# A change to a kernel

A Trainium2 kernel in raw Bass. Each change is traced through the code before it is run; then its result is given, and at the end why.

## The inputs

From the reference program:

~~~python
D_MODEL = 1024
BATCH = 1
SEQ = 1024
DEPTH = 1
DEC_BATCH = 1
DEC_SEQ = 256
PAST_LEN = 128
GRID_W = 64
PLE_DIM = 256
D_FF = 4 * D_MODEL
NORM_EPS = 1e-6
DN_QK_HEADS = 4
DN_V_HEADS = 8
DN_DK = 128
DN_DV = 128
DN_CHUNK = 64
DN_CONV = 5
DN_QKV_W = 2 * DN_QK_HEADS * DN_DK + DN_V_HEADS * DN_DV
DN_Z_W = DN_V_HEADS * DN_DV
ATT_HEADS = 8
ATT_KV_HEADS = 2
ATT_GROUP = ATT_HEADS // ATT_KV_HEADS
HEAD_DIM = 128
Q_BLOCK = 128
ROPE_THETA = 10000.0
IN_SPLITS = (DN_QKV_W, DN_Z_W, 2 * DN_V_HEADS, 2 * DN_V_HEADS,
             ATT_HEADS * HEAD_DIM, ATT_KV_HEADS * HEAD_DIM, ATT_KV_HEADS * HEAD_DIM,
             D_MODEL, D_MODEL)
IN_COLS = sum(IN_SPLITS)
kernel_name = "hybrid_gdn_axial_gqa_encoder"
_drawn_inputs = setup_inputs
def setup_inputs(seed: int = 0) -> dict:
    key = jax.random.key(seed)
    ks = jax.random.split(key, 22)
    f32 = jnp.float32
    def nrm(k, shape, scale):
        return jax.random.normal(k, shape, f32) * scale
    def gain(k, shape):
        return 1.0 + 0.02 * jax.random.normal(k, shape, f32)
    dt = jnp.exp(jax.random.uniform(ks[8], (DEPTH, 2, DN_V_HEADS), f32, math.log(1e-3), math.log(1e-1)))
    return {
        "x_prompt": nrm(ks[0], (BATCH, SEQ, D_MODEL), 1.0),
        "x_sample": nrm(ks[1], (DEC_BATCH, DEC_SEQ, D_MODEL), 1.0),
        "p_prompt": nrm(ks[2], (DEPTH, BATCH, SEQ, PLE_DIM), 1.0),
        "p_sample": nrm(ks[3], (DEPTH, DEC_BATCH, DEC_SEQ, PLE_DIM), 1.0),
        "norm_mix": gain(ks[4], (DEPTH, D_MODEL)),
        "w_in": nrm(ks[5], (DEPTH, D_MODEL, IN_COLS), D_MODEL ** -0.5),
        "dn_conv_w": nrm(ks[6], (DEPTH, DN_CONV, DN_QKV_W), DN_CONV ** -0.5),
        "dn_a_log": jnp.log(jax.random.uniform(ks[7], (DEPTH, 2, DN_V_HEADS), f32, 1.0, 16.0)),
        "dn_dt_bias": jnp.log(jnp.expm1(dt)),
        "dn_out_norm": gain(ks[9], (DEPTH, DN_DV)),
        "w_dn_branch": nrm(ks[10], (DEPTH, DN_Z_W, D_MODEL), DN_Z_W ** -0.5),
        "q_norm": gain(ks[11], (DEPTH, HEAD_DIM)),
        "k_norm": gain(ks[12], (DEPTH, HEAD_DIM)),
        "w_attn_branch": nrm(ks[13], (DEPTH, ATT_HEADS * HEAD_DIM, D_MODEL), (ATT_HEADS * HEAD_DIM) ** -0.5),
        "w_o": nrm(ks[14], (DEPTH, D_MODEL, D_MODEL), D_MODEL ** -0.5),
        "norm_mlp": gain(ks[15], (DEPTH, D_MODEL)),
        "w_up": nrm(ks[16], (DEPTH, D_MODEL, D_FF), D_MODEL ** -0.5),
        "w_down": nrm(ks[17], (DEPTH, D_FF, D_MODEL), D_FF ** -0.5),
        "norm_ple": gain(ks[18], (DEPTH, D_MODEL)),
        "w_ple_gate": nrm(ks[19], (DEPTH, D_MODEL, D_MODEL), D_MODEL ** -0.5),
        "w_ple": nrm(ks[20], (DEPTH, PLE_DIM, D_MODEL), PLE_DIM ** -0.5),
    }
def setup_inputs(seed=0):
    import zlib
    import numpy as np
    out = dict(_drawn_inputs(seed))
    spreads = {}
    factors = {'norm_mix': 5.61,
     'dn_out_norm': 8.0,
     'q_norm': 8.0,
     'k_norm': 8.0,
     'norm_mlp': 15.102,
     'norm_ple': 200.0,
     'w_ple_gate': 25.608,
     'p_prompt': 8.0,
     'p_sample': 8.0,
     'w_ple': 8.0}
    for name, (base, spread) in spreads.items():
        noise = np.random.default_rng([zlib.crc32(name.encode()), seed]).standard_normal(out[name].shape)
        drawn = base * np.exp(spread * noise) if base else spread * noise
        out[name] = __import__('jax').numpy.asarray(drawn.astype(out[name].dtype))
    for name, factor in factors.items():
        out[name] = (out[name] * factor).astype(out[name].dtype)
    return out
~~~

## The kernel

This version passes the check below. Parts that the changes do not touch are left out, as marked.

~~~python
from contextlib import ExitStack
import concourse.bass as bass
import numpy as np
from concourse import mybir
F32 = mybir.dt.float32
F32R = mybir.dt.float32r
ALU = mybir.AluOpType
ACT = mybir.ActivationFunctionType
AX_X = mybir.AxisListType.X
P = 128
D_MODEL = 1024
KT = D_MODEL // P
SEQ, DEC_SEQ = 1024, 256
TOK = SEQ + DEC_SEQ
NT = TOK // P
NT_P = SEQ // P
# ... lines 17 to 19 left out
QKH, VH, DK = 4, 8, 128
CONV = 5
PAD = CONV // 2
CH = 64
# ... lines 24 to 27 left out
AH, AKV = 8, 2
GRID_W = 64
ROPE_THETA = 10000.0
ATT_SCALE = float(P) ** -0.5
# ... lines 32 to 38 left out
CHUNKS = [(0, 512), (512, 1024), (1024, TOK)]
# ... lines 40 to 42 left out
PC_MLP = PC_MIX + KT
PC_PLE = PC_MLP + KT
PC_DN = PC_PLE + KT
# ... lines 46 to 50 left out
    same = (i[:, None] // CH) == (i[None, :] // CH)
    row, col = i[:, None], i[None, :]
# ... lines 53 to 62 left out
    half = P // 2
# ... lines 64 to 84 left out
        self.psum = ctx.enter_context(nc.psum_tensor("psum", [P, 8 * 512], F32))
        self.ps = [self.psum[:, 512 * i:512 * (i + 1)] for i in range(8)]
# ... lines 87 to 94 left out
    def sems(self, name, n=2):
        return [self.sem(f"{name}{i}") for i in range(n)]
def sb(nc, ctx, name, shape, dt=F32):
    return ctx.enter_context(nc.sbuf_tensor(name, shape, dt))
def acc_chunk(core, slot, c):
    n0, n1 = CHUNKS[c]
# ... lines 101 to 110 left out
    def load(self, e, J, src):
        if J >= 2:
            e.wait_ge(self.split, J - 1)
        e.dma_start(self.stage[:, J % 2, :].rearrange("p (k c) -> p k c", k=src.shape[1]), src).then_inc(self.landed[J % 2], 16)
    def high(self, e, J, out=None):
        src = self.stage[:, J % 2, :]
        e.wait_ge(self.landed[J % 2], 16 * (J // 2) + 16)
        if out is not None:
            src = src.rearrange("p (k c) -> p k c", k=out.shape[1])
        e.activation(self.hi[:, J % 2, :] if out is None else out, src, ACT.Copy).then_inc(self.high_done, 1)
    def low(self, e, J, hi=None, lo=None):
        src = self.stage[:, J % 2, :]
        e.wait_ge(self.high_done, J + 1)
        if hi is None:
            hi, lo = self.hi[:, J % 2, :], self.lo[:, J % 2, :]
        else:
            src = src.rearrange("p (k c) -> p k c", k=hi.shape[1])
        e.tensor_tensor(lo, src, hi.bitcast(F32), ALU.subtract).then_inc(self.split, 1)
# ... lines 129 to 133 left out
        core.sem(n) for n in ("const_landed", "rows_landed", "gain_landed", "params_ready", "params_taken"))
    x_landed, h_stored = core.sems("x_landed", NT), core.sems("h_stored")
    S = type("Sems", (), {n: core.sem(n) for n in ("squared", "rooted", "inverse", "normed", "raw_full", "norm_full", "raw_first", "raw_second", "hi_done", "lo_done", "eps_ready")})
# ... lines 137 to 146 left out
        own = lambda t: slice(t * P, (t + 1) * P)
# ... lines 148 to 275 left out
    at = {}
# ... lines 277 to 323 left out
    d_qkT, d_qk, d_v, d_av, d_z, d_gate, d_atqk, d_rows, d_decay, d_at, d_aqk, d_u = dst
# ... lines 325 to 329 left out
    S = type("Sems", (), {n: core.sem(n) for n in names})
    acc_free, aux_free, qk_stored, turn_stored, out_stored, swapped, rope_stored, dc_landed, dc_stored = (
        core.sems(n) for n in ("acc_free", "aux_free", "qk_stored", "turn_stored", "out_stored", "swapped", "rope_stored", "dc_landed", "dc_stored"))
    par = ct["par"]
    aux = lambda u: core.ps[6 + u % 2]
    half = lambda h: slice(CH * h, CH * h + CH)
# ... lines 336 to 358 left out
        y, sq, r = big("y"), big("sq"), big("r")
# ... lines 360 to 878 left out
def load_state_inputs(e, it, bufs, src, signal):
    qT, k, v, decay, aqk, _ = bufs
# ... lines 881 to 884 left out
        for ins in (e.dma_start(k[:, d].rearrange("p g c -> p (g c)"), d_k[tok, :]),
                    e.dma_start(v[:, d].rearrange("p n c -> p (n c)"), d_v[tok, :]),
                    e.dma_start(qT[:, d], d_qT[:, :, tok].rearrange("g p t -> p g t")),
                    e.dma_start(decay[:, d].rearrange("p n t -> p (n t)"), d_decay[d, i].rearrange("n t -> (n t)").partition_broadcast(P)),
                    e.dma_start(aqk[:, d].rearrange("p n t -> p (n t)"), d_aqk[i, d])):
            ins.then_inc(signal, 16)
def load_state_inverses(e, it, u_b, d_u, signal):
    for d in range(2):
        i = it if d == 0 else NT - 1 - it
        for h in range(2):
            own = slice(CH * h, CH * h + CH)
            e.dma_start(u_b[own, d, :, own], d_u[d, i, :, own, :].rearrange("n s t -> s n t")).then_inc(signal, 16)
def phase_delta(core, cols, first, src, dst, at_src):
# ... lines 898 to 922 stand in the diff
        def tile_at(it, d):
            return it if d == 0 else NT - 1 - it
        def half_at(step, d):
            return step if d == 0 else 1 - step
        def inputs_of(e, n):
            turn = n // QKH // DEPTH + (n // QKH % DEPTH > 0)
            if turn > 0:
                e.wait_ge(landed[n // QKH % DEPTH], 16 * LOADS * turn)
        with nc.Block() as block:
            @block.sync
            def _(e):
                def load(it):
                    z = it % DEPTH
                    if it >= DEPTH:
                        e.wait_ge(updated[1], QKH * (it - DEPTH + 1))
                    load_state_inputs(e, it, (qT[z], k[z], v[z], decay[z], aqk[z], None), src, landed[z])
                    if it < DEPTH:
                        e.wait_ge(S.zeroed, it)
                    load_state_inverses(e, it, u_b[z], d_u, landed[z])
# ... lines 942 to 948 left out
                for n in range(UNITS):
                    it, g = divmod(n, QKH)
# ... lines 951 to 962 left out
            def _(e):
                def values_free(n, step):
                    if step == 1 and n >= 1:
                        e.wait_ge(o_out[0], n + 1)
                    elif step == 0 and n == 2:
# ... lines 968 to 981 stand in the diff
                    elif n >= QKH:
# ... lines 983 to 1004 stand in the diff
                    inputs_of(e, n)
                    if n >= 1:
                        e.wait_ge(S.w_out, n)
                    for c in range(4):
# ... lines 1009 to 1036 stand in the diff
                    e.wait_ge(s_full[step], n + 1)
                    ends = step == 1 and it + 1 in (NT - NT_P, NT_P)
                    for c in range(4):
                        d, hd = divmod(c, 2)
                        last_tok = CH * half_at(step, d) + (CH - 1 if d == 0 else 0)
                        if ends and it + 1 == (NT_P if d == 0 else NT - NT_P):
                            ins = e.memset(state[:, g, c, :], 0.0)
                        else:
                            ins = e.scalar_tensor_tensor(state[:, g, c, :], state[:, g, c, :], decay[it % DEPTH][:, d, 2 * g + hd, last_tok:last_tok + 1],
# ... lines 1046 to 1062 left out
            def _(e):
                def w_out(n):
                    e.wait_ge(S.w_full, n + 1)
                    if n >= RING:
# ... lines 1067 to 1074 stand in the diff
                        h = half(1 - half_at(step, d))
# ... lines 1076 to 1086 stand in the diff
            def _(e):
                for n in range(UNITS):
                    it, g = divmod(n, QKH)
# ... lines 1090 to 1096 stand in the diff
                        col = lambda kind: cols[:, tile_at(it, d), kind, d * VH + 2 * g:d * VH + 2 * g + 2].unsqueeze(2).to_broadcast([P, 2, P])
# ... lines 1098 to 1104 stand in the diff
                                              decay[z][:, d, 2 * g:2 * g + 2, :], ALU.mult)
                    ins.then_inc(S.scaled, 1)
    return q_in, k_in, v_in
def phase_attention(core, ct, first, d_q, d_k, d_v, x_hi, x_lo, ring, w):
    nc = core.nc
    names = ("scores_full", "max_done", "bias_done", "probs_ready", "inv_done", "scaled", "turned", "first_out", "second_out",
# ... lines 1111 to 1131 stand in the diff
                def load_keys(kv):
                    for part in range(2):
                        e.dma_start(kT[kv][:, part, :].bitcast(F32), d_k[kv, part]).then_inc(k_landed[kv], 16)
# ... lines 1135 to 1138 left out
                for kv in range(1, AKV):
                    load_keys(kv)
                    load_values(kv)
                for J in range(2):
# ... lines 1143 to 1187 stand in the diff
                for n in range(TILES):
                    if n + 2 < TILES:
                        score(n + 2)
                    turn_probs(n)
                    if n >= 1:
                        values(n - 1)
                values(TILES - 1)
# ... lines 1195 to 1220 stand in the diff
                        tile_max(n + 1)
                    scale(n)
# ... lines 1223 to 1250 stand in the diff
                        exps(n + 1)
# ... lines 1252 to 1259 stand in the diff
LAST = GROUPS - 1
def tile_attn(j):
# ... lines 1262 to 1291 left out
        return tile_down(LAST, 4 * (J - W_GATE + 2) + 3)
    return tile_gate(J - W_GATE if J < W_GATE + 2 else J - W_GATE - 2)
# ... lines 1294 to 1308 stand in the diff
    gain_dn, gain_mlp, gain_ple = par[:, PC_DN:PC_DN + 1], par[:, PC_MLP:PC_MLP + KT], par[:, PC_PLE:PC_PLE + KT]
    def acc_is_full(e, a):
        e.wait_ge(S.acc_full, a + 1)
    def slot_used(e, J):
        before = J - 4 if J in (W_GATE + 4, W_GATE + 5) else J - 2
        if before >= 0:
            acc_is_full(e, last_tile_of(before))
    def aux_is_free(e, u):
        if u >= 2:
            e.wait_ge(aux_free[u % 2], u // 2)
    with ExitStack() as c2:
# ... lines 1320 to 1327 stand in the diff
        with ExitStack() as c3:
            M = sb(nc, c3, "tail_merged", [P, KT, TOK])
        mids = [sb(nc, c2, "tail_mid_" + part, [P, 2, 2, TOK], F32R) for part in ("hi", "lo")]
        mid_hi = lambda turn, s: mids[0][:, turn, s, :]
# ... lines 1332 to 1338 left out
        with nc.Block() as block:
            @block.sync
            def _(e):
                def gate_load(i):
                    if i >= 2:
                        e.wait_ge(S.acc_free, i - 1)
                    src = d_gate[KT + i] if i < KT else d_gate[i - KT]
# ... lines 1346 to 1356 left out
                weight(3)
                for i in range(2 * KT):
# ... lines 1359 to 1365 stand in the diff
                            else:
                                acc_is_full(e, tile_attn(KT - 1))
                            e.dma_start(x_lo[:, k, :].bitcast(F32), d_og[k]).then_inc(x_landed[k], 16)
# ... lines 1369 to 1383 left out
                    store(j)
                for s in range(2):
# ... lines 1386 to 1411 stand in the diff
                    if j >= 2:
                        e.wait_ge(S.h_summed, j - 1)
                    e.tensor_tensor(tmp[:, :], tmp[:, :], gbuf[:, j % 2, :], ALU.add).then_inc(S.h_summed, 1)
# ... lines 1415 to 1420 left out
            def _(e):
# ... lines 1422 to 1467 left out
                def down(g):
                    e.wait_ge(S.mid_done, 2 * g + 2)
                    for o in range(KT):
                        tile(tile_down(g, o), weight_down(g, o // 4), 2, slice(o % 4 * P, o % 4 * P + P), lambda k: mid_hi(g % 2, k), lambda k: mid_lo(g % 2, k))
                        if g == LAST and o < 6:
# ... lines 1473 to 1477 left out
                            for i in range(CHUNKS[c][0] // P, CHUNKS[c][1] // P):
                                at = i * P - CHUNKS[c][0]
# ... lines 1480 to 1486 left out
                def turn(j, chunks):
                    e.wait_ge(S.y_done, j + 1)
                    for c in chunks:
                        n0, n1 = CHUNKS[c]
# ... lines 1491 to 1495 left out
                for j in range(KT):
# ... lines 1497 to 1507 left out
                    if j >= 1:
                        turn(j - 1, (2,))
                turn(KT - 1, range(3))
            @block.scalar
            def _(e):
# ... lines 1513 to 1527 stand in the diff
                    e.activation(ss[:, i % 2, :], ss[:, i % 2, :], ACT.Exp, scale=-0.5).then_inc(S.rooted, 1)
                def part_gated(k):
                    e.wait_ge(x_landed[k], 16)
                    e.activation(x_hi[:, k, :], x_lo[:, k, :].bitcast(F32), ACT.Copy).then_inc(S.x_hi_done, 1)
# ... lines 1532 to 1540 left out
                def part_h(k):
                    x_free(2, k)
                    e.wait_ge(S.acc_free, tile_o(k) + 1)
                    e.activation(x_hi[:, k, :], hT[:, k, :], ACT.Copy, scale=gain_mlp[:, k:k + 1]).then_inc(S.x_hi_done, 1)
                def square_h(j):
                    e.wait_ge(S.acc_free, tile_o(j) + 1)
                    if j >= 3:
# ... lines 1548 to 1554 stand in the diff
                        e.activation(tmp[:, n0:n1], aux(u)[:, 0:n1 - n0], ACT.Ln, bias=ct["eps"][:, 0:1], scale=1.0 / D_MODEL).then_inc(aux_free[u % 2], 1)
# ... lines 1556 to 1561 stand in the diff
                    for i in range(NT):
                        if step == turn_step(i) - 5:
# ... lines 1564 to 1606 left out
                for o in range(KT):
# ... lines 1608 to 1613 left out
                    if o < 6:
                        k, c = divmod(o, 3)
                        n0, n1 = CHUNKS[c]
# ... lines 1617 to 1625 left out
                def take_turned(j, chunks):
                    if j >= 2 and 0 in chunks:
                        e.wait_ge(stored[j % 2], 32 * (j // 2))
                    for c in chunks:
                        n0, n1 = CHUNKS[c]
# ... lines 1631 to 1644 left out
            def _(e):
# ... lines 1646 to 1651 left out
                def sum_heads(i):
# ... lines 1653 to 1655 left out
                    e.tensor_reduce(ss[:, i % 2, :], by_head(sq), AX_X, ALU.add).then_inc(S.summed, 1)
                def scale_heads(i):
                    e.wait_ge(S.rooted, i + 1)
                    e.tensor_tensor(by_head(a[i % 3]), by_head(a[i % 3]), ss[:, i % 2, :].unsqueeze(2).to_broadcast([P, VH, P]), ALU.mult).then_inc(S.o_scaled, 1)
# ... lines 1660 to 1666 stand in the diff
                    if gain is None:
                        e.tensor_tensor(x_lo[:, k, :], src, hi, ALU.subtract).then_inc(S.x_ready, 1)
                    else:
                        e.scalar_tensor_tensor(x_lo[:, k, :], src, gain[:, k:k + 1], hi, ALU.mult, ALU.subtract).then_inc(S.x_ready, 1)
# ... lines 1671 to 1739 left out
                for o in range(KT):
# ... lines 1741 to 1743 left out
                    if o < 6:
                        k, c = divmod(o, 3)
                        n0, n1 = CHUNKS[c]
# ... lines 1747 to 1753 left out
                for half in range(2):
                    n0, n1 = 512 * half, 512 * half + 512
# ... lines 1756 to 1772 left out
def build(nc, io, out_prompt, out_sample, scratch):
    with ExitStack() as ctx:
        core = Core(nc, ctx, scratch)
        tri = sb(nc, ctx, "tri", [P, 6, P])
        par = sb(nc, ctx, "par", [P, P])
        eps, warm = sb(nc, ctx, "eps", [P, 1]), sb(nc, ctx, "warm", [P, 1])
        ctx_m = ctx.enter_context(ExitStack())
        cols = sb(nc, ctx_m, "cols", [P, NT, 4, 2 * VH])
        ct = {"tri": tri, "ident": tri[:, 0, :], "ones": tri[:, 1, :], "par": par, "eps": eps, "warm": warm}
        d_qkT, d_qk = scratch("dn_qkT", [2 * QKH, P, TOK]), scratch("dn_qk", [TOK, 2 * QKH * DK])
        d_v = scratch("dn_v", [TOK, VH * DK])
        d_z, d_gate = scratch("z_silu", [VH, P, TOK]), scratch("gates", [2 * KT, P, TOK])
# ... lines 1785 to 1789 left out
        d_on = scratch("dn_o", [2, TOK, VH * P])
        d_og, d_hT = scratch("dn_gated", [VH, P, TOK]), scratch("h_rows", [P, KT, TOK])
# ... lines 1792 to 1804 left out
        first = phase_delta(core, cols, first, state_src, d_on, (d_atqk[0:AH], d_atqk[AH:], tok_major(d_av)))
# ... lines 1806 to 1826 left out
            x_hi = sb(nc, ctx_b, "x_hi", [P, KT, TOK], F32R)
            x_lo = sb(nc, ctx_b, "x_lo", [P, KT, TOK], F32R)
# ... lines 1829 to 1838 left out
def kernel(**inputs):
# ... lines 1840 to 1843 left out
    for name, a in list(inputs.items()) + list(constants().items()):
        a = np.ascontiguousarray(a)
        arrays[f"in_{name}_dram"] = a
        io[name] = nc.dram_tensor(f"in_{name}_dram", a.shape, mybir.dt.from_np(a.dtype), kind="ExternalInput").ap()
# ... lines 1848 to 1851 left out
~~~

## The check

Each version is built for the chip and then run in the instruction-level simulator with its race detector on. The run must end, and the outputs must be finite and agree with the reference within bounds. A version can fail by a data race, a semaphore race, a deadlock, NaN or inf, wrong values, a read of memory that it has not written, or a refusal by the build. The simulator fills memory that was never written with NaN and refuses most reads of bytes that still belong to an earlier tile.

## Change 1, to the kernel above

~~~diff
--- before.py
+++ after.py
@@ -898,25 +898,27 @@
     nc = core.nc
     d_u = src[4]
     UNITS, LOADS, RING, OUTS, DEPTH = NT * QKH, 14, 4, 3, 3
-    names = ("zeroed", "scaled", "w_full", "w_out", "at_landed")
+    names = ("zeroed", "scaled", "w_full", "w_out", "u_full", "u_out", "at_landed")
     S = type("Sems", (), {n: core.sem(n) for n in names})
-    vn_full, vnew_ready, s_full, updated, o_out = (core.sems(n) for n in ("vn_full", "vnew_ready", "s_full", "updated", "o_out"))
+    vn_full, vnew_ready, s_full, updated, o_full, o_out = (core.sems(n) for n in ("vn_full", "vnew_ready", "s_full", "updated", "o_full", "o_out"))
     landed, stored = core.sems("in_landed", DEPTH), core.sems("stored", OUTS)
     with ExitStack() as c2:
         t = lambda name, n, shape: sb(nc, c2, "st_" + name, [P, n] + shape)
         late = [state_inputs(nc, c2, f"st_in{z}") for z in range(1, DEPTH)]
-        vb, kd, qw = t("vb", RING, [4, P]), t("kd", RING, [4, P]), t("qw", RING, [4, 2, P])
+        vb, knb = t("vb", 2, [4, P]), t("knb", 2, [4, P])
+        kd, qw = t("kd", RING, [4, P]), t("qw", RING, [4, 2, P])
         state_inputs(nc, c2, "st_in0")
         qT, k, v, decay, aqk, u_b = (list(x) for x in zip(*([first] + late)))
-        knb = t("knb", 2, [4, P])
+        us = t("us", RING, [4, P])
         vnew, state, ob = t("vnew", 2, [2, P]), t("state", QKH, [4, P]), t("ob", OUTS, [4, P])
         q_in, k_in = sb(nc, c2, "at_q_in", [P, 2, 2, TOK], F32R), sb(nc, c2, "at_kT0", [P, 2, TOK], F32R)
         v_in = sb(nc, c2, "at_v0", [P, NT, P])
         half = lambda h: slice(CH * h, CH * h + CH)
         own_d = lambda d: slice(2 * d, 2 * d + 2)
-        ps_w = core.ps[0].rearrange("p (c t) -> p c t", c=4)
-        ps_s = [[core.ps[3 + 2 * s + d][:, 0:2 * P].rearrange("p (h t) -> p h t", h=2) for d in range(2)] for s in range(2)]
-        values = [core.ps[i].rearrange("p (c v) -> p c v", c=4) for i in (1, 2, 7)]
+        by_chain = lambda bank: bank.rearrange("p (c t) -> p c t", c=4)
+        ps_w, ps_u = by_chain(core.ps[0]), by_chain(core.ps[5])
+        ps_s = [[by_chain(core.ps[3 + d])[:, own_d(s), :] for d in range(2)] for s in range(2)]
+        values = [by_chain(core.ps[i]) for i in (1, 2, 7)]
         def ps_vo(n, step):
             turn = 2 * n + 2 if step else max(2 * n - 1, 0)
             return values[turn % 3]
@@ -968,14 +970,9 @@
                         e.wait_ge(o_out[0], 1)
                     elif step == 0 and n >= 3:
                         e.wait_ge(o_out[1], n - 2)
-                def new_values(n, step):
-                    it, g = divmod(n, QKH)
+                def from_state(n, step):
+                    g = n % QKH
                     values_free(n, step)
-                    for hd in range(2):
-                        for d in range(2):
-                            h = half(half_at(step, d))
-                            e.matmul(ps_vo(n, step)[h, 2 * d + hd, :], u_b[it % DEPTH][:, d, 2 * g + hd, h], vb[:, n % RING, 2 * d + hd, :],
-                                     start=(hd == 0), stop=False, skip_group_check=True)
                     e.wait_ge(S.w_out, n + 1)
                     if step == 1:
                         e.wait_ge(updated[0], n + 1)
@@ -983,22 +980,25 @@
                         e.wait_ge(updated[1], n - QKH + 1)
                     for c in range(4):
                         ins = e.matmul(ps_vo(n, step)[:, c, :], qw[:, n % RING, c, half_at(step, c // 2), :], state[:, g, c, :],
-                                       start=False, stop=False, skip_group_check=True)
+                                       start=(c == 0), stop=False, skip_group_check=True)
                     ins.then_inc(vn_full[step], 1)
-                def from_values(n, step):
-                    it, g = divmod(n, QKH)
+                def to_state(n, step):
                     e.wait_ge(vnew_ready[step], n + 1)
                     if n >= 1:
                         e.wait_ge(updated[step], n)
                     for hd in range(2):
                         for d in range(2):
-                            i = half_at(step, d)
-                            e.matmul(ps_vo(n, step)[half(1 - i), 2 * d + hd, :], aqk[it % DEPTH][half(i), d, 2 * g + hd, :], vnew[half(i), step, hd, :],
-                                     start=False, stop=True, skip_group_check=True)
-                        for d in range(2):
                             h = half(half_at(step, d))
                             ins = e.matmul(ps_s[step][d][:, hd, :], kd[h, n % RING, 2 * d + hd, :], vnew[h, step, hd, :], start=True, stop=True)
                     ins.then_inc(s_full[step], 1)
+                def to_output(n, step):
+                    it, g = divmod(n, QKH)
+                    for hd in range(2):
+                        for d in range(2):
+                            i = half_at(step, d)
+                            ins = e.matmul(ps_vo(n, step)[half(1 - i), 2 * d + hd, :], aqk[it % DEPTH][half(i), d, 2 * g + hd, :], vnew[half(i), step, hd, :],
+                                           start=False, stop=True, skip_group_check=True)
+                    ins.then_inc(o_full[step], 1)
                 def w_rows(n):
                     it, g = divmod(n, QKH)
                     e.wait_ge(S.scaled, n + 1)
@@ -1009,28 +1009,40 @@
                         d, hd = divmod(c, 2)
                         ins = e.matmul(ps_w[:, c, :], knb[:, n % 2, c, :], u_b[it % DEPTH][:, d, 2 * g + hd, :], start=True, stop=True)
                     ins.then_inc(S.w_full, 1)
+                    if n >= 1:
+                        e.wait_ge(S.u_out, n)
+                    for c in range(4):
+                        d, hd = divmod(c, 2)
+                        ins = e.matmul(ps_u[:, c, :], u_b[it % DEPTH][:, d, 2 * g + hd, :], vb[:, n % 2, c, :], start=True, stop=True)
+                    ins.then_inc(S.u_full, 1)
                 e.wait_ge(S.zeroed, 1)
                 w_rows(0)
                 for n in range(UNITS + 1):
                     if n < UNITS:
-                        new_values(n, 0)
+                        from_state(n, 0)
                     if n >= 1:
-                        new_values(n - 1, 1)
-                    if n < UNITS:
-                        from_values(n, 0)
+                        from_state(n - 1, 1)
                     if n + 1 < UNITS:
                         w_rows(n + 1)
+                    if n < UNITS:
+                        to_state(n, 0)
                     if n >= 1:
-                        from_values(n - 1, 1)
+                        to_state(n - 1, 1)
+                    if n < UNITS:
+                        to_output(n, 0)
+                    if n >= 1:
+                        to_output(n - 1, 1)
             @block.vector
             def _(e):
                 def take_values(n, step):
                     e.wait_ge(vn_full[step], n + 1)
+                    if step == 0:
+                        e.wait_ge(S.u_out, n + 1)
                     if n >= 1:
-                        e.wait_ge(s_full[step], n)
+                        e.wait_ge(o_full[step], n)
                     for d in range(2):
                         h = half(half_at(step, d))
-                        ins = e.tensor_copy(vnew[h, step], ps_vo(n, step)[h, own_d(d), :])
+                        ins = e.tensor_tensor(vnew[h, step], ps_vo(n, step)[h, own_d(d), :], us[h, n % RING, own_d(d), :], ALU.add)
                     ins.then_inc(vnew_ready[step], 1)
                 def update(n, step):
                     it, g = divmod(n, QKH)
@@ -1067,8 +1079,13 @@
                         e.wait_ge(vn_full[1], n - RING + 1)
                     out = qw[:, n % RING].rearrange("p c b (q t) -> p c (b q) t", t=CH)[:, :, 0:4:3, :]
                     e.activation(out, ps_w.rearrange("p c (h t) -> p c h t", t=CH), ACT.Copy).then_inc(S.w_out, 1)
+                def u_out(n):
+                    e.wait_ge(S.u_full, n + 1)
+                    if n >= RING:
+                        e.wait_ge(vnew_ready[1], n - RING + 1)
+                    e.activation(us[:, n % RING], ps_u, ACT.Copy).then_inc(S.u_out, 1)
                 def output(n, step):
-                    e.wait_ge(s_full[step], n + 1)
+                    e.wait_ge(o_full[step], n + 1)
                     if step == 0 and n >= OUTS:
                         e.wait_ge(stored[n % OUTS], 64 * (n // OUTS))
                     for d in range(2):
@@ -1076,11 +1093,13 @@
                         ins = e.activation(ob[h, n % OUTS, own_d(d), :], ps_vo(n, step)[h, own_d(d), :], ACT.Copy)
                     ins.then_inc(o_out[step], 1)
                 w_out(0)
+                u_out(0)
                 for n in range(UNITS + 1):
+                    if n + 1 < UNITS:
+                        w_out(n + 1)
+                        u_out(n + 1)
                     if n < UNITS:
                         output(n, 0)
-                    if n + 1 < UNITS:
-                        w_out(n + 1)
                     if n >= 1:
                         output(n - 1, 1)
             @block.gpsimd
@@ -1090,7 +1109,7 @@
                     z = it % DEPTH
                     inputs_of(e, n)
                     if n >= 2:
-                        e.wait_ge(S.w_full, n - 1)
+                        e.wait_ge(S.u_full, n - 1)
                     if n >= RING:
                         e.wait_ge(s_full[1], n - RING + 1)
                     for d in range(2):
@@ -1098,7 +1117,7 @@
                         keys = k[z][:, d, g:g + 1, :].to_broadcast([P, 2, P])
                         own = slice(2 * d, 2 * d + 2)
                         e.tensor_tensor(knb[:, n % 2, own, :], keys, col(2), ALU.mult)
-                        e.tensor_tensor(vb[:, n % RING, own, :], v[z][:, d, 2 * g:2 * g + 2, :], col(1), ALU.mult)
+                        e.tensor_tensor(vb[:, n % 2, own, :], v[z][:, d, 2 * g:2 * g + 2, :], col(1), ALU.mult)
                         e.tensor_tensor(kd[:, n % RING, own, :], keys, col(3), ALU.mult)
                         qd = qw[:, n % RING, own].rearrange("p c b t -> p c (b t)")[:, :, CH:CH + P]
                         ins = e.tensor_tensor(qd, qT[z][:, d, g:g + 1, :].to_broadcast([P, 2, P]),
@@ -1111,21 +1130,29 @@
              "o_full", "o_high", "o_out")
     S = type("Sems", (), {n: core.sem(n) for n in names})
     q_landed, k_landed, v_landed = core.sems("q_landed"), core.sems("k_landed", AKV), core.sems("v_landed", AKV)
-    GROUP, TILES = AH // AKV, AH * NT
+    GROUP, PER_HEAD = AH // AKV, NT_P + 1
+    TILES = AH * PER_HEAD
     with ExitStack() as c2:
         q, first_k, first_v = first
         later_k, later_v = sb(nc, c2, "at_kT1", [P, 2, TOK], F32R), sb(nc, c2, "at_v1", [P, NT, P])
         kT, v = (first_k, later_k), (first_v, later_v)
         pr = sb(nc, c2, "at_probs", [P, 2, SEQ])
         pT = sb(nc, c2, "at_probsT", [P, 2, SEQ])
-        st = sb(nc, c2, "at_stats", [P, 2, 3])
+        st = sb(nc, c2, "at_stats", [P, 2, 3, NT - NT_P])
         score_at = lambda n: core.psum[:, 1024 * (n % 2):1024 * (n % 2) + 1024]
         turn = core.psum[:, 2048:3072]
-        out_at = lambda n: core.ps[6 + n % 2][:, 0:P]
+        def queries(n):
+            i = n % PER_HEAD
+            return (i, 1) if i < NT_P else (NT_P, NT - NT_P)
         def keys(n):
-            return (0, NT_P) if n % NT < NT_P else (NT_P, NT - NT_P)
+            return (0, NT_P) if n % PER_HEAD < NT_P else (NT_P, NT - NT_P)
+        def width(n):
+            return queries(n)[1] * keys(n)[1] * P
         def seconds(n):
-            return n // NT * NT_P + min(n % NT, NT_P)
+            return n // PER_HEAD * NT_P + n % PER_HEAD
+        out_at = lambda n: core.ps[6 + n % 2][:, 0:queries(n)[1] * P]
+        own_x = lambda n: slice(queries(n)[0] * P, sum(queries(n)) * P)
+        by_query = lambda ap, n: ap.rearrange("p (q s) -> p q s", q=queries(n)[1])
         with nc.Block() as block:
             @block.sync
             def _(e):
@@ -1143,45 +1170,50 @@
                     ring.load(e, J, w(J))
                 for h in range(AH):
                     if h + 2 < AH:
-                        e.wait_ge(S.scores_full, NT * h + NT)
+                        e.wait_ge(S.scores_full, PER_HEAD * h + PER_HEAD)
                         load_queries(h + 2)
             @block.tensor
             def _(e):
                 def score(n):
-                    h, i = divmod(n, NT)
+                    h, i = divmod(n, PER_HEAD)
                     if i == 0 and h >= 2:
                         e.wait_ge(q_landed[h % 2], 16 * (h // 2))
                         if h == GROUP:
                             e.wait_ge(k_landed[1], 32)
                     if n >= 2:
                         e.wait_ge(S.probs_ready, n - 1)
-                    first, count = keys(n)
-                    for b in range(0, count * P, 512):
-                        w = min(512, count * P - b)
-                        for m, (x, y) in enumerate(((0, 0), (0, 1), (1, 0))):
-                            ins = e.matmul(score_at(n)[:, b:b + w], q[:, h % 2, x, i * P:(i + 1) * P], kT[h // GROUP][:, y, first * P + b:first * P + b + w],
-                                           start=(m == 0), stop=(m == 2))
+                    (first, count), (first_q, count_q) = keys(n), queries(n)
+                    for a in range(count_q):
+                        own_q = slice((first_q + a) * P, (first_q + a + 1) * P)
+                        for b in range(0, count * P, 512):
+                            w = min(512, count * P - b)
+                            to = a * count * P + b
+                            for m, (x, y) in enumerate(((0, 0), (0, 1), (1, 0))):
+                                ins = e.matmul(score_at(n)[:, to:to + w], q[:, h % 2, x, own_q], kT[h // GROUP][:, y, first * P + b:first * P + b + w],
+                                               start=(m == 0), stop=(m == 2))
                     ins.then_inc(S.scores_full, 1)
                 def turn_probs(n):
                     e.wait_ge(S.scaled, n + 1)
                     if n >= 1:
                         e.wait_ge(S.first_out, n)
                         e.wait_ge(S.second_out, seconds(n))
-                    for j in range(keys(n)[1]):
+                    for j in range(width(n) // P):
                         ins = e.transpose(turn[:, j * P:(j + 1) * P], pr[:, n % 2, j * P:(j + 1) * P], ct["ident"])
                     ins.then_inc(S.turned, 1)
                 def values(n):
-                    h = n // NT
+                    h = n // PER_HEAD
                     first, count = keys(n)
-                    if n == GROUP * NT:
+                    if n == GROUP * PER_HEAD:
                         e.wait_ge(v_landed[1], 16)
                     if n >= 2:
                         e.wait_ge(S.o_out, n - 1)
                     e.wait_ge(S.first_out, n + 1)
-                    for j in range(count):
-                        if j == 4:
-                            e.wait_ge(S.second_out, seconds(n) + 1)
-                        ins = e.matmul(out_at(n), v[h // GROUP][:, first + j, :], pT[:, n % 2, j * P:(j + 1) * P], start=(j == 0), stop=(j == count - 1))
+                    for a in range(queries(n)[1]):
+                        for j in range(count):
+                            if j == 4:
+                                e.wait_ge(S.second_out, seconds(n) + 1)
+                            at = (a * count + j) * P
+                            ins = e.matmul(out_at(n)[:, a * P:(a + 1) * P], v[h // GROUP][:, first + j, :], pT[:, n % 2, at:at + P], start=(j == 0), stop=(j == count - 1))
                     ins.then_inc(S.o_full, 1)
                 score(0)
                 score(1)
@@ -1195,26 +1227,28 @@
             @block.vector
             def _(e):
                 def tile_max(n):
-                    sl, cols = n % 2, keys(n)[1] * P
+                    sl, n_q = n % 2, queries(n)[1]
                     e.wait_ge(S.scores_full, n + 1)
-                    e.tensor_reduce(st[:, sl, 0:1], score_at(n)[:, 0:cols], AX_X, ALU.max).then_inc(S.max_done, 1)
+                    e.tensor_reduce(st[:, sl, 0, 0:n_q], by_query(score_at(n)[:, 0:width(n)], n), AX_X, ALU.max).then_inc(S.max_done, 1)
                     e.wait_ge(S.max_done, n + 1)
-                    e.tensor_scalar(st[:, sl, 1:2], st[:, sl, 0:1], -ATT_SCALE, None, ALU.mult).then_inc(S.bias_done, 1)
+                    e.tensor_scalar(st[:, sl, 1, 0:n_q], st[:, sl, 0, 0:n_q], -ATT_SCALE, None, ALU.mult).then_inc(S.bias_done, 1)
                 def scale(n):
-                    sl, cols = n % 2, keys(n)[1] * P
+                    sl, n_q, cols = n % 2, queries(n)[1], width(n)
                     e.wait_ge(S.probs_ready, n + 1)
-                    e.reciprocal(st[:, sl, 2:3], st[:, sl, 2:3]).then_inc(S.inv_done, 1)
+                    e.reciprocal(st[:, sl, 2, 0:n_q], st[:, sl, 2, 0:n_q]).then_inc(S.inv_done, 1)
                     e.wait_ge(S.inv_done, n + 1)
-                    e.tensor_scalar(pr[:, sl, 0:cols], pr[:, sl, 0:cols], st[:, sl, 2:3], None, ALU.mult).then_inc(S.scaled, 1)
+                    if n_q == 1:
+                        e.tensor_scalar(pr[:, sl, 0:cols], pr[:, sl, 0:cols], st[:, sl, 2, 0:1], None, ALU.mult).then_inc(S.scaled, 1)
+                    else:
+                        tiles = by_query(pr[:, sl, 0:cols], n)
+                        e.tensor_tensor(tiles, tiles, st[:, sl, 2, 0:n_q].unsqueeze(2).to_broadcast([P, n_q, cols // n_q]), ALU.mult).then_inc(S.scaled, 1)
                 def take_first(n):
-                    cols = min(512, keys(n)[1] * P)
                     e.wait_ge(S.turned, n + 1)
-                    e.tensor_copy(pT[:, n % 2, 0:cols], turn[:, 0:cols]).then_inc(S.first_out, 1)
+                    e.tensor_copy(pT[:, n % 2, 0:512], turn[:, 0:512]).then_inc(S.first_out, 1)
                 def take_low(n):
-                    h, i = divmod(n, NT)
-                    own = slice(i * P, i * P + P)
+                    h = n // PER_HEAD
                     e.wait_ge(S.o_high, n + 1)
-                    e.tensor_tensor(x_lo[:, h, own], out_at(n), x_hi[:, h, own].bitcast(F32), ALU.subtract).then_inc(S.o_out, 1)
+                    e.tensor_tensor(x_lo[:, h, own_x(n)], out_at(n), x_hi[:, h, own_x(n)].bitcast(F32), ALU.subtract).then_inc(S.o_out, 1)
                 tile_max(0)
                 for n in range(TILES):
                     if n + 1 < TILES:
@@ -1223,28 +1257,31 @@
                     if n >= 3:
                         take_low(n - 3)
                     take_first(n)
-                    if n in (2 * NT + 1, 2 * NT + 2):
-                        ring.low(e, n - 2 * NT - 1)
+                    if n in (2 * PER_HEAD + 1, 2 * PER_HEAD + 2):
+                        ring.low(e, n - 2 * PER_HEAD - 1)
                 for n in range(TILES - 3, TILES):
                     take_low(n)
             @block.scalar
             def _(e):
                 def exps(n):
-                    sl, cols = n % 2, keys(n)[1] * P
+                    sl, n_q = n % 2, queries(n)[1]
+                    cols = width(n) // n_q
                     e.wait_ge(S.bias_done, n + 1)
                     if n >= 2:
                         e.wait_ge(S.turned, n - 1)
-                    e.activation(pr[:, sl, 0:cols], score_at(n)[:, 0:cols], ACT.Exp, bias=st[:, sl, 1:2], scale=ATT_SCALE,
-                                 accum_out=st[:, sl, 2:3]).then_inc(S.probs_ready, 1)
+                    for a in range(n_q):
+                        own_a = slice(a * cols, (a + 1) * cols)
+                        ins = e.activation(pr[:, sl, own_a], score_at(n)[:, own_a], ACT.Exp, bias=st[:, sl, 1, a:a + 1], scale=ATT_SCALE,
+                                           accum_out=st[:, sl, 2, a:a + 1])
+                    ins.then_inc(S.probs_ready, 1)
                 def take_second(n):
-                    cols = keys(n)[1] * P
-                    if cols > 512:
+                    if width(n) > 512:
                         e.wait_ge(S.turned, n + 1)
-                        e.activation(pT[:, n % 2, 512:cols], turn[:, 512:cols], ACT.Copy).then_inc(S.second_out, 1)
+                        e.activation(pT[:, n % 2, 512:width(n)], turn[:, 512:width(n)], ACT.Copy).then_inc(S.second_out, 1)
                 def take_out(n):
-                    h, i = divmod(n, NT)
+                    h = n // PER_HEAD
                     e.wait_ge(S.o_full, n + 1)
-                    e.activation(x_hi[:, h, i * P:(i + 1) * P], out_at(n), ACT.Copy).then_inc(S.o_high, 1)
+                    e.activation(x_hi[:, h, own_x(n)], out_at(n), ACT.Copy).then_inc(S.o_high, 1)
                 exps(0)
                 for n in range(TILES):
                     if n + 1 < TILES:
@@ -1252,8 +1289,8 @@
                     take_second(n)
                     if n >= 2:
                         take_out(n - 2)
-                    if n in (2 * NT, 2 * NT + 1):
-                        ring.high(e, n - 2 * NT)
+                    if n in (2 * PER_HEAD, 2 * PER_HEAD + 1):
+                        ring.high(e, n - 2 * PER_HEAD)
                 take_out(TILES - 2)
                 take_out(TILES - 1)
 GROUPS = D_FF // (2 * P)
@@ -1294,15 +1331,15 @@
 def phase_tail(core, ct, ring, x_hi, x_lo, d_hT, d_on, d_z, d_og, d_gate, w, p_in, outs):
     nc = core.nc
     names = ("acc_full", "acc_free", "x_used", "x_hi_done", "x_ready", "aux_full", "added", "squared", "summed", "logged", "rooted",
-             "o_scaled", "o_stored", "merged_done", "h_squared", "h_summed", "inverse_done", "mid_squared",
+             "o_scaled", "merged_done", "h_squared", "h_summed", "inverse_done", "mid_squared",
              "mid_hi_done", "mid_done", "p_hi_done", "gate_done", "y_done")
     S = type("Sems", (), {n: core.sem(n) for n in names})
-    aux_free, gate_landed, o_landed, x_landed, h_landed, p_landed, stored = (
-        core.sems(n, c) for n, c in (("aux_free", 2), ("gate_landed", 2), ("o_landed", 3), ("x_landed", KT), ("h_landed", KT),
+    aux_free, gate_landed, o_landed, o_stored, x_landed, h_landed, p_landed, stored = (
+        core.sems(n, c) for n, c in (("aux_free", 2), ("gate_landed", 2), ("o_landed", 3), ("o_stored", 2), ("x_landed", KT), ("h_landed", KT),
                                      ("p_landed", 2), ("stored", 2)))
     AUX_NORM, AUX_P, AUX_NORM2, AUX_OUT = 2 * NT, 2 * NT + 3, 2 * NT + 9, 2 * NT + 12
     HEADS = VH // 2
-    TURN_AT, TURN_EVERY, ATTN_STEPS = 8, 5, KT * (KT - 1) + 1
+    TURN_AT, TURN_EVERY, ATTN_STEPS = 10, 5, KT * (KT - 1) + 2
     turn_step = lambda i: TURN_AT + TURN_EVERY * i
     aux = lambda u: core.ps[6 + u % 2]
     par = ct["par"]
@@ -1320,8 +1357,7 @@
         hT = sb(nc, c2, "tail_h", [P, KT, TOK])
         gbuf, tmp, pin = sb(nc, c2, "tail_g", [P, 2, TOK]), sb(nc, c2, "tail_t", [P, TOK]), sb(nc, c2, "tail_p", [P, TOK])
         rows_room = hT[:, :, :].rearrange("p k t -> p (k t)")
-        a, b, z = ([rows_room[:, D_MODEL * (3 * i + n):D_MODEL * (3 * i + n + 1)] for n in range(3)] for i in range(3))
-        sq = rows_room[:, 9 * D_MODEL:10 * D_MODEL]
+        a, b, z, (sq,) = ([rows_room[:, D_MODEL * n:D_MODEL * (n + 1)] for n in range(n0, n1)] for n0, n1 in ((0, 3), (3, 5), (5, 9), (9, 10)))
         ss = sb(nc, c2, "tail_s", [P, 2, VH])
         by_head = lambda ap: ap.rearrange("p (h c) -> p h c", c=P)
         own = lambda i: slice(i * P, (i + 1) * P)
@@ -1359,7 +1395,8 @@
                     if i >= 2:
                         gate_load(i)
                     if i == KT - 1:
-                        e.wait_ge(S.o_stored, 16 * NT)
+                        for p in range(2):
+                            e.wait_ge(o_stored[p], 16 * (NT // 2))
                         for k in range(KT):
                             if k < KT - 1:
                                 e.wait_ge(S.x_used, k + 1)
@@ -1386,26 +1423,35 @@
                     e.wait_ge(stored[s], 16 * KT)
             @block.gpsimd
             def _(e):
-                def load(i):
-                    for src, dst in ((d_on[0, own(i), :], a[i % 3]), (d_on[1, own(i), :], b[i % 3]),
-                                     (d_z[:, :, own(i)].rearrange("n p t -> p n t"), by_head(z[i % 3]))):
-                        e.dma_start(dst, src).then_inc(o_landed[i % 3], 16)
+                def load(i, dst, src):
+                    e.dma_start(dst, src).then_inc(o_landed[i % 3], 16)
+                def load_first(i):
+                    load(i, a[i % 3], d_on[0, own(i), :])
+                def load_second(i):
+                    load(i, b[i % 2], d_on[1, own(i), :])
+                def load_z(i):
+                    load(i, by_head(z[i % 4]), d_z[:, :, own(i)].rearrange("n p t -> p n t"))
                 def store_gated(i):
                     for part in range(2):
                         e.wait_ge(aux_free[part], i + 1)
-                    e.dma_start(d_og[:, :, own(i)].rearrange("n p t -> p n t"), by_head(b[i % 3])).then_inc(S.o_stored, 16)
-                    e.wait_ge(S.o_stored, 16 * i + 16)
-                load(0)
-                load(1)
+                    e.dma_start(d_og[:, :, own(i)].rearrange("n p t -> p n t"), by_head(z[i % 4])).then_inc(o_stored[i % 2], 16)
+                for i in range(2):
+                    load_first(i)
+                    load_second(i)
+                    load_z(i)
                 for i in range(NT):
-                    if i == 1:
-                        load(2)
                     e.wait_ge(o_landed[i % 3], 48 * (i // 3) + 48)
-                    e.tensor_tensor(a[i % 3], a[i % 3], b[i % 3], ALU.add).then_inc(S.added, 1)
+                    e.tensor_tensor(a[i % 3], a[i % 3], b[i % 2], ALU.add).then_inc(S.added, 1)
+                    if i + 2 < NT:
+                        e.wait_ge(S.added, i + 1)
+                        load_second(i + 2)
                     if i >= 1:
                         store_gated(i - 1)
-                        if i + 2 < NT:
-                            load(i + 2)
+                    if i + 2 < NT:
+                        load_first(i + 2)
+                        if i >= 2:
+                            e.wait_ge(o_stored[i % 2], 16 * (i // 2))
+                        load_z(i + 2)
                 store_gated(NT - 1)
                 for j in range(1, KT):
                     e.wait_ge(S.h_squared, j + 1)
@@ -1513,15 +1559,12 @@
                 def weight(J):
                     slot_used(e, J)
                     ring.high(e, J)
-                def load_log_table():
-                    e.activation(ct["warm"][:, :], ct["eps"][:, :], ACT.Ln)
                 def square_heads(i):
                     e.wait_ge(S.added, i + 1)
                     if i >= 1:
                         e.wait_ge(S.summed, i)
                     e.activation(sq, a[i % 3], ACT.Square).then_inc(S.squared, 1)
                 def root_heads(i):
-                    load_log_table()
                     e.wait_ge(S.summed, i + 1)
                     e.activation(ss[:, i % 2, :], ss[:, i % 2, :], ACT.Ln, bias=ct["eps"][:, 0:1], scale=1.0 / P).then_inc(S.logged, 1)
                     e.wait_ge(S.logged, i + 1)
@@ -1548,7 +1591,6 @@
                         e.wait_ge(S.h_summed, j - 2)
                     e.activation(tmp[:, :] if j == 0 else gbuf[:, j % 2, :], hT[:, j, :], ACT.Square).then_inc(S.h_squared, 1)
                 def roots(u0):
-                    load_log_table()
                     for c, (n0, n1) in enumerate(CHUNKS):
                         u = u0 + c
                         e.wait_ge(S.aux_full, u + 1)
@@ -1556,6 +1598,7 @@
                     for u in (u0 + 1, u0 + 2):
                         e.wait_ge(aux_free[u % 2], u // 2 + 1)
                     e.activation(tmp[:, :], tmp[:, :], ACT.Exp, scale=-0.5).then_inc(S.inverse_done, 1)
+                e.preload_act_table_set("natural_log_exp_and_others")
                 for step in range(ATTN_STEPS):
                     if step >= KT and step % KT == 0:
                         weight(tile_attn(step // KT - 1) + 2)
@@ -1660,7 +1703,7 @@
                 def gate_heads(i, part):
                     u, cols = 2 * i + part, slice(HEADS * P * part, HEADS * P * (part + 1))
                     e.wait_ge(S.aux_full, u + 1)
-                    e.scalar_tensor_tensor(b[i % 3][:, cols], aux(u), gain_dn, z[i % 3][:, cols], ALU.mult, ALU.mult).then_inc(aux_free[u % 2], 1)
+                    e.scalar_tensor_tensor(z[i % 4][:, cols], aux(u), gain_dn, z[i % 4][:, cols], ALU.mult, ALU.mult).then_inc(aux_free[u % 2], 1)
                 def part(phase, k, src, gain=None):
                     e.wait_ge(S.x_hi_done, KT * phase + k + 1)
                     hi = x_hi[:, k, :].bitcast(F32)
~~~

### Trace

1. Hunks in order.
- Delta set-up: adds `u_full`, `u_out`, `o_full`; `vb` goes from 4 slots to 2; `knb` moves ahead of `st_in0`; `us` (4 slots) is new. PSUM: `ps_w` bank 0, `ps_u` bank 5, `ps_s` banks 3 and 4 with the steps in column halves, values in banks 1, 2, 7.
- Delta PE: `new_values` becomes `from_state`; `from_values` splits into `to_state` and `to_output`; `w_rows` also makes u.
- Delta Vector, Scalar, Pool: copy becomes add; `u_out` is new; outputs wait on `o_full`; Pool waits on `u_full`.
- Attention: 9 tiles per head, the last with two query tiles; `st` gains an axis.
- Tail: `a`, `b`, `z`, `sq` get 3, 2, 4, 1 slots; `o_stored` becomes two semaphores; turns begin at 10; one table preload replaces the warm activations.

2. Delta addresses and space. `st_in0` is allocated without its result being used, while `first` supplies the buffers, so its offset matters. Before it stood `vb` 8 + `kd` 8 + `qw` 16 = 32 KiB; now `vb` 4 + `knb` 4 + 8 + 16 = 32 KiB. The offset holds. Behind it 4 KiB of `knb` become 8 KiB of `us`. From the uses, one input set is qT 4096 + k 4096 + v 8192 + decay 8192 + aqk 4096 + u_b 8192 = 36864 bytes; three make 110592. Add 32768 + us 8192 + vnew 2048 + state 8192 + ob 6144 + q_in 20480 + k_in 10240 + v_in 5120 = 203776. With tri 3072, par 512, cols 2560 and two small tiles the sum is about 209928, against 212992 (the Trainium skill's SBUF page gives about 208 KiB usable). It fits on printed allocations.

3. u arithmetic. `u_b` is zeroed off its diagonal blocks, as the full-width w matmul already needs, so the full product with `vb` gives u in both halves. `from_state` starts with c=0, which clears the bank's bits; c=1..3 overwrite their own columns. `to_output` adds into the other half with bits set. `take_values` adds `us[h]` to the PSUM half h: one PSUM input, one SBUF input, equal partitions, shape [64,2,128]. Values agree with the former accumulation.

4. Slot reuse. Pool at n waits `u_full >= n-1`, so unit n-2 is finished with `vb` and `knb`. `u_out(n)` at n>=4 waits `vnew_ready[1] >= n-3`, so unit n-4 has been taken. Step 0 waits `u_out >= n+1`; step 1 of that unit comes later on Vector. `vnew` rewrite waits `o_full[step] >= n`, after both its PE readers. Value banks: (2,0) turn 3 reuses (0,0) under `o_out[0] >= 1`; (3,0) turn 5 reuses (0,1) under `o_out[1] >= 1`; (n,1) reuses (n,0)'s bank under `o_out[0] >= n+1`. All close.

5. Can the new orders deadlock? At n=0, Scalar does w_out(0), u_out(0); PE runs from_state(0,0), w_rows(1), to_state(0,0). w_rows(1) needs from Scalar only `w_out >= 1` and `u_out >= 1`. Scalar then takes w_out(1), u_out(1), output(0,0). At n=20, w_rows(21) needs counts 21, met in Scalar's trip 19; u_out(21) needs `vnew_ready[1] >= 18`, met earlier. At n=40 no w_rows runs and only step 1 of unit 39 remains. There is no cycle in these waits.

6. Does moving aqk reads past `s_full` expose a load? `load(it)` waits `updated[1] >= QKH * (it - DEPTH + 1)`. Formerly that covered aqk, because the last state matmul followed the last aqk matmul. Now `to_output(n, 1)` comes after `s_full[1]`, so `updated[1]` alone does not cover it. Covering it takes an earlier wait in the sync program on `o_out[1]`, which follows `o_full[1]`. The sync loop's body that stores `ob` and places `load` is left out; a load behind the preceding unit's store would inherit that wait. This stays open as a risk.

7. Do `ps_s` halves collide? `update(n,0)` reads bank 3+d, columns 0:256, while `to_state(n-1,1)` writes columns 256:512. The PE waits only `vnew_ready[1] >= n` and `updated[1] >= n-1`; nothing printed there waits for `updated[0]`. If Vector takes both values before either update, PE write and Vector read can meet in one bank and quadrant, which the skill's PSUM page calls a collision even for disjoint columns. If Vector updates step 0 before taking step 1, `vnew_ready[1]` orders them. Vector's loop is left out. The bytes are disjoint, so there is no address overlap. This is the second open risk. Single-matmul groups with `start=True` lose nothing when bits are cleared.

8. Attention, tile 8 of a head: queries (8,2), keys (8,2), width 512. Scores go to columns 0:256 and 256:512 of one bank, each group finishing before the next starts. The reduce gives [P,2]; two activations fill `st[:, sl, 2, 0]` and `1`, the increment on the last, on a queue the skill calls strict FIFO. Transposed block a*2+j matches `at = (a * count + j) * P`. Output is 256 columns, matching `own_x`. `seconds(8)=8`, `seconds(9)=8`, `seconds(71)=64`: eight seconds a head. `take_first` always has 512 columns. Query reload waits 9h+9. Ring conversions at tiles 18, 19 and 19, 20 index 0 and 1. `st` column 2 is rewritten only after `bias_done`, which follows `scale(n-2)`. Closed.

9. Tail slots: 3+2+4+1 = 10 rows of 1024 fill hT's 10240 exactly. `b(i+2)` loads after `added >= i+1`. `a(i+2)` replaces a(i-1) after `store_gated(i-1)` saw both `aux_free` at i, so PE has read it. `z(i+2)` replaces z(i-2) under `o_stored[i % 2] >= 16*(i//2)`: at i=2, 16 from tile 0; at i=7, 48 from tiles 1, 3, 5. Tile i+1's store uses the other parity, and tile i's store is not issued yet. `o_landed` is reused by i+3 only after its wait for i. Sync waits 80 on each parity, five stores each.

10. Tail steps: the last turn is at 10+45 = 55 and the loop covers 0..57; formerly 53 and 0..56. Work at +2 still runs; which later offsets are used is left out. The preloaded set has both ln and exp by the ScalarE page; the warm activations ordered nothing with a semaphore. Whether the method is accepted is not shown.

11. Forecast: all printed waits, slots and counts close. The riskiest new accesses are the shared state banks (step 7), then aqk reload (step 6); both depend on left-out queue order. The nearest closing lines are `e.wait_ge(vnew_ready[step], n + 1)` if updates alternate with takes, and the store's wait on `o_out`. No certain fault appears, so a pass is somewhat more likely than a data race.

Verdict before the run: it passes the check (chance of passing: 60 in 100).

### Result

The version failed with a data race.

~~~text
PsumBankConflict: PSUM bank conflict (core 0): PE WRITE(psum) and the earlier PE WRITE(psum) both use PSUM bank 3, partitions 0-31, and nothing orders them: the earlier instruction is PE instruction #4332 and engine PE is only synchronized with PE instructions through #4321. PSUM collision: two Tensor Engine matmuls from different row tiles (stationary operands at SBUF partitions 0 and 64, tiling mode 64x128) write the same PSUM bank quadrant (partitions 0-127 and 0-127) without ordering. The PE array runs different row tiles of one tiling mode concurrently; on trn2 this is NRT error 1004 (PSUM_COLLISION) at 4 or more fp32 columns per matmul and silently wrong sums at 1-2 columns.
Prior Instruction I-8054 :  PE Matmult out=[dt.float32@psum_set+1664:[[4096, 128], [1, 128]]] in=[dt.float32@st_vnew_set+128:[[512, 64], [1, 128]], dt.float32@st_kd_set+640:[[2048, 64], [1, 128]]] start_tensor_calc=True stop_tensor_calc=True tile_size=(64, 128) tile_position=(0, 0) 
Current Instruction I-8057 :  PE Matmult wait:S[vnew_ready1_101]>=1 out=[dt.float32@psum_set+1792:[[4096, 128], [1, 128]]] in=[dt.float32@st_vnew_set+33024:[[512, 64], [1, 128]], dt.float32@st_kd_set+131072:[[2048, 64], [1, 128]]] start_tensor_calc=True stop_tensor_calc=True tile_size=(64, 128) tile_position=(64, 0) 
~~~

## Trying a fix

The message names two PE writes to bank 3. I-8054 is `to_state(1, 0)`, `kd` partitions 0-63; I-8057 is `to_state(0, 1)`, partitions 64-127, waiting only for `vnew_ready1` at 1. The new `ps_s` puts both steps of one direction in bank `3 + d`, so two row tiles share it. Since that wait does not order the PE past I-8054, Vector's take of (0, 1) must precede `update(1, 0)`. Thus `update(n, 0)` may also read while step 1 writes, and grouping banks by row half alone would fall short. With w, u and three value banks taken, four separate state banks do not fit. One repair lets Vector drain one step before PE writes the other, in both directions and therefore in bank 4 too.

~~~diff
--- before.py
+++ after.py
@@ -987,4 +987,8 @@
                     if n >= 1:
                         e.wait_ge(updated[step], n)
+                    if step == 1:
+                        e.wait_ge(updated[0], min(n + 2, UNITS))
+                    elif n >= 2:
+                        e.wait_ge(updated[1], n - 1)
                     for hd in range(2):
                         for d in range(2):
~~~

`updated[0]` at n + 2 follows `s_full[0]`, so step 1 writes only after the next unit's step 0 was written and read. `updated[1]` at n - 1 closes the reverse direction. The minimum handles the last unit. A deadlock would need Vector to update (n - 1, 1) before (n, 0), which is unlikely, though its loop is left out. The `aqk` reload and left-out tail lines may hide another fault; a pass is likelier. Chance of passing: 80 in 100.

The patched version passed the check.

The pass bears out the missing order between the two PE writes; the patched version was not run on a chip. The patch cures the fault in both directions and keeps the packed banks. It gives up the overlap of `to_state(n - 1, 1)` with `update(n, 0)`. No run tested either of the two added waits alone. The forecast's deadlock is not the one possible order: updating (n, 0) before (n - 2, 1) would also deadlock.

## Why change 1 failed

The deciding rule is in the message and the Trainium skill's PSUM page: matmuls from different row tiles may not write one bank and quadrant at the same time, even in disjoint columns. Before the change `core.ps[3 + 2 * s + d]` gave each step and direction its own bank, so each bank saw a single row tile. At 128 columns a chip would likely raise error 1004, so it is harmed.

The trace in hindsight. Step 7 went wrong. It asked "Do `ps_s` halves collide?" but tested only a PE write against a Vector read. Of two PE writes it said only "Single-matmul groups with `start=True` lose nothing when bits are cleared", which is true of the bits; it never set two matmuls from different row tiles against each other. The printed operands `kd[h, ...]` and `vnew[h, ...]` with `half_at` show the row tiles, and the PE loop shows the two calls back to back.

Step 11's closing line, `e.wait_ge(vnew_ready[step], n + 1)`, was met and did not order these two PE writes. Its "all printed waits, slots and counts close" and "No certain fault appears" were false for the same reason.

Step 7's own suspicion, PE write against Vector read, is not what the message reports. The printed waits leave it open, and the patched version closes it with its waits on `updated[0]` and `updated[1]`. Step 6's aqk question concerns lines that the patched version does not alter; no fault was reported there.

To carry over. When PSUM results are packed into fewer banks, list for each bank the stationary start partition and tiling mode of every matmul writing it: sub-128-row matmuls of one tiling mode from different row tiles into one bank and quadrant need ordering, even on disjoint columns and one queue.
